# A change to a kernel

A Trainium2 kernel in raw Bass. Each change is traced through the code before it is run; then its result is given, and at the end why.

## The inputs

From the reference program:

~~~python
D_MODEL = 1024
BATCH = 1
SEQ = 256
DEPTH = 2
N_HEADS = 8
N_KV_HEADS = 2
HEAD_DIM = 64
ATTN_WIDTH = N_HEADS * HEAD_DIM
KV_WIDTH = N_KV_HEADS * HEAD_DIM
WINDOW = 128
ROT_DIM = HEAD_DIM // 4
ROPE_THETA = 500000.0
HGRN_HEADS = 4
HGRN_HEAD_DIM = 128
HGRN_WIDTH = HGRN_HEADS * HGRN_HEAD_DIM
CHUNK = 64
NORM_EPS = 1e-6
MASK_VALUE = -1e30
SPLITS = (ATTN_WIDTH, KV_WIDTH, KV_WIDTH, ATTN_WIDTH,
          HGRN_WIDTH, HGRN_WIDTH, HGRN_WIDTH, HGRN_WIDTH,
          D_MODEL, D_MODEL)
IN_WIDTH = 2 * ATTN_WIDTH + 2 * KV_WIDTH + 4 * HGRN_WIDTH + 2 * D_MODEL
N_MIXERS = 2
N_A = (DEPTH + 1) // 2
N_B = DEPTH // 2
A_HEADS = 16
A_QK_DIM = 64
A_V_DIM = 64
A_KV_RANK = 256
IDX_HEADS = 8
IDX_DIM = 64
TOPK_MAX = 256
A_SPLITS = [A_HEADS * A_QK_DIM,
            A_HEADS * A_QK_DIM + A_KV_RANK,
            A_HEADS * A_QK_DIM + A_KV_RANK + IDX_HEADS * IDX_DIM,
            A_HEADS * A_QK_DIM + A_KV_RANK + IDX_HEADS * IDX_DIM + IDX_DIM]
B_HEADS = 8
def setup_inputs(seed=0):
    out = dict(first_inputs(seed))
    for name, value in second_inputs(seed + 1).items():
        if name != "x":
            out[name + "_2"] = value
    return out
def setup_inputs(seed=0):
    import zlib
    import numpy as np
    out = dict(_drawn_inputs(seed))
    spreads = {}
    factors = {'norm_w': 3.656,
     'attn_sinks': 8.0,
     'hgrn_norm_w': 5.477,
     'lb_logits': 8.0,
     'ada_b_2': 3.616,
     'a_kv_norm_2': 8.0,
     'b_subln_2': 8.0}
    for name, (base, spread) in spreads.items():
        noise = np.random.default_rng([zlib.crc32(name.encode()), seed]).standard_normal(out[name].shape)
        drawn = base * np.exp(spread * noise) if base else spread * noise
        out[name] = __import__('jax').numpy.asarray(drawn.astype(out[name].dtype))
    for name, factor in factors.items():
        out[name] = (out[name] * factor).astype(out[name].dtype)
    return out
~~~

## The kernel

This version passes the check below. Parts that the changes do not touch are left out, as marked.

~~~python
from contextlib import ExitStack
import numpy as np
import concourse.bass as bass
from concourse import mybir
ALU = mybir.AluOpType
ACT = mybir.ActivationFunctionType
AX = mybir.AxisListType
F32 = mybir.dt.float32
F32R = mybir.dt.float32r
I32 = mybir.dt.int32
P = 128
T = 256
NT = T // P
D = 1024
KT = D // P
HD = 64
HALF = 512
EPS = 1e-6
LN_EPS = 1e-5
NEG = -1e30
LOWEST = -3e38
TOPK = 64
ALPHA = 4 ** 0.25
LAM_INIT = 0.8 - 0.6 * float(np.exp(-0.3))
RING = 4
PARTS = 3
NBUCKET = 32
DIST = 3 * P - 1
ROPE_HALF = 8
QUAD = 4
LEVELS = 8
CHUNK = 64
ARENA = 65
TURN = float(2 * np.pi)
TURN_PARTS = [6.28125, 0.0019350051879882812, 3.0199159819567e-07]
ROUNDER = 1.5 * 2.0 ** 23
SIN_MAX = 3.1415925
SPAN = 4 * HALF
ADA_ROWS = 32
ADA_GROUPS = [(layer, g) for layer in range(2) for g in range(3)]
# ... lines 41 to 47 stand in the diff
def bucket_onehot():
    edges = list(range(16)) + [int(np.ceil(16 * 8 ** (k / 16) - 1e-9)) for k in range(16)] + [T]
    table = np.zeros((NBUCKET + 1, DIST), np.float32)
    for b in range(NBUCKET):
        table[b, edges[b] + P - 1:edges[b + 1] + P - 1] = 1.0
    table[0, :P - 1] = 1.0
    table[NBUCKET, :P - 1] = NEG
    return table
def build_program(nc, I, out):
    with ExitStack() as ctx:
        def sb(name, shape, dt=F32):
            return ctx.enter_context(nc.sbuf_tensor(name, shape, dt))
        sems = {}
        def S(name):
            if name not in sems:
                sems[name] = ctx.enter_context(nc.semaphore(name))
            return sems[name]
        lin_ps = ctx.enter_context(nc.psum_tensor("lin_ps", [P, 4, HALF], F32))
        tmp_ps = ctx.enter_context(nc.psum_tensor("tmp_ps", [P, 4, HALF], F32))
        ring = sb("ring", [P, RING, 4, HALF])
        x = sb("x", [P, NT, D])
        whi = sb("whi", [P, PARTS, 2, HALF], F32R)
        wlo = sb("wlo", [P, PARTS, 2, HALF], F32R)
        hThi = sb("hThi", [P, KT, T], F32R)
        hTlo = sb("hTlo", [P, KT, T], F32R)
        hbhi = sb("hbhi", [P, 2, QUAD, T], F32R)
        hblo = sb("hblo", [P, 2, QUAD, T], F32R)
        ident = sb("ident", [P, P])
        band = sb("band", [P, T])
        levelmask = sb("levelmask", [P, LEVELS, P])
        chunkmask = sb("chunkmask", [P, 4 * T])
        stackA = sb("stackA", [P, P])
        stackB = sb("stackB", [5 + 8 * KT, P])
        colA = sb("colA", [P, P])
        colB = sb("colB", [P, 5 + 8 * KT])
        fold = sb("fold", [P, KT])
        sinks = sb("sinks", [P, 16])
        lamb = sb("lamb", [P, 4, HD])
        posi = sb("posi", [P, NT], I32)
        posf = sb("posf", [P, NT])
        invf = sb("invf", [P, ROPE_HALF])
        ang = sb("ang", [P, NT, 2, ROPE_HALF])
        angk = sb("angk", [P, NT, 2, ROPE_HALF])
        trig = sb("trig", [P, NT, 2, ROPE_HALF])
        lbw = sb("lbw", [P, 6, 4])
        lams = sb("lams", [P, 8])
        half = sb("half", [P, NT, 8])
        warm = sb("warm", [P, HALF], F32R)
        csil = sb("csil", [P, KT, ADA_ROWS])
        ones = sb("ones", [P, P])
        adaacc = sb("adaacc", [P, HALF])
        modc = sb("modc", [P, 2, 4, KT])
        gmod = sb("gmod", [P, 2, D])
        relT = sb("relT", [NBUCKET + 1, 16])
        lnp = sb("lnp", [P, 2, D])
        st = sb("st", [P, 3, 2, 8])
        bns = sb("bns", [P, NT, 2, 6])
        mv = sb("mv", [P, NT, 2])
        qst = sb("qst", [P, 8, 6, QUAD])
        rden = sb("rden", [P, NT, 16])
        ropet = sb("ropet", [P, 4, 10, ROPE_HALF])
        hs = sb("hs", [P, NT, D])
        iw = sb("iw", [P, NT, 8])
        top8 = sb("top8", [P, 8])
        arena = sb("arena", [P, ARENA * 1024 // 4])
        scratch = nc.dram_tensor("relvec_dram", (16, DIST), F32).ap()
        def at(k, *shape):
            n = int(np.prod(shape))
            v = arena[:, int(k * 1024):int(k * 1024) + n]
            names = " ".join(f"d{j}" for j in range(len(shape)))
            return v if len(shape) == 1 else v.rearrange(
                f"p ({names}) -> p {names}", **{f"d{j}": s for j, s in enumerate(shape)})
        qkv = at(0, NT, 768)
        zs = at(1.5, NT, HALF)
        ga = at(2.5, NT, D)
        gh = at(4.5, NT, D)
        vh = at(6.5, NT, HALF)
        zg = at(7.5, NT, HALF)
        qin = at(8.5, 4, T)
        kin = at(9.5, 4, T)
# ... lines 128 to 162 left out
        def read_of(name):
# ... lines 164 to 166 left out
            half, n = turn_lin[name]
            return S(f"lin_read{half}"), n + 1
# ... lines 169 to 171 left out
        def win(w, c0, n, k0=0):
            return w[k0 * P:(k0 + 4) * P, c0:c0 + n].rearrange("(k p) n -> p k n", p=P)
# ... lines 174 to 176 left out
        def _(pe):
# ... lines 178 to 204 left out
            def reserve(width, *parts):
                reserved.append(len(halves))
                unit(parts, width)
# ... lines 208 to 245 left out
            def open_lin(name, half=None):
                half = 1 - lin_last[0] if half is None else half
                lin_last[0] = half
                n = lin_turns[half]
                lin_turns[half] += 1
                turn_lin[name] = (half, n)
                if n:
                    pe.wait_ge(S(f"lin_read{half}"), n)
                return lin_ps[:, 2 * half:2 * half + 2, :]
# ... lines 255 to 265 left out
            def linear_part(name, w, c0, n, src, k0, kts=KT, k_src=0, half=None,
                            mid=None):
                if k0 == 0:
                    opened[name] = open_lin(name, half)
                ps = opened[name]
                for r, hi, lo in take_halves(n, (slice(0, n), win(w, c0, n, k0))):
# ... lines 272 to 283 left out
            def feat_units(name, ps, w, c0, src):
                for k0 in (0, 4):
                    for r, hi, lo in take_halves(HALF, (slice(0, HALF), win(w, c0, HALF, k0))):
                        operand(k0 + r)
                        for k in range(2):
                            kk = k0 + r + k
                            for c in range(4):
                                cols = slice(c * P, (c + 1) * P)
# ... lines 292 to 295 left out
            def reserve_feat(w, c0):
                for k0 in (0, 4):
                    reserve(HALF, (slice(0, HALF), win(w, c0, HALF, k0)))
# ... lines 299 to 327 left out
            def last_by_tiles(name, ys, w, k0, src, k_src, *names):
                held = []
                for c in range(2):
                    for r, hi, lo in take_halves(HALF, (slice(0, HALF), win(w, c * HALF, HALF, k0))):
# ... lines 332 to 349 left out
            def ada_close(in_lin=False):
                if closed[0] == slabs[0] // KT:
                    return
                n = closed[0]
                closed[0] += 1
                g = ADA_GROUPS[n][1]
                ps = open_tmp(f"adaT{n}")
                wait_read(visits[-1][0])
                for c in range(4):
                    mm = pe.transpose(ps[:, 0, c * P:(c + 1) * P], adaacc[:, c * P:(c + 1) * P], ident[:])
                close_tmp(mm, f"adaT{n}")
                if g in ADA_GATE:
                    ps = open_lin(f"adaG{n}") if in_lin else open_tmp(f"adaG{n}")
                    for h in range(2):
                        row = ADA_ROWS * (ADA_GATE[g][1] + h)
                        mm = pe.matmul(ps[:, h, :], ones[row:row + 1, :], adaacc[row:row + 1, :], start=True, stop=True)
                    if in_lin:
                        mm.then_inc(S("gate_rows"), 1)
                        finished(f"adaG{n}", (S("gate_rows"), bump("gate_rows")))
                    else:
                        close_tmp(mm, f"adaG{n}")
            def ada(n, close=True):
                if close:
                    ada_close()
                name = f"ada{len(visits)}"
                visits.append((name, slabs[0]))
                ps = open_tmp(name)
                for s in range(n):
                    group, k = divmod(slabs[0], KT)
                    slabs[0] += 1
                    layer, g = ADA_GROUPS[group]
                    slot = take((slice(0, HALF), I["ada_w_2"][layer, k * P:(k + 1) * P, g * SPAN:(g + 1) * SPAN]
                                 .rearrange("p (a n) -> p a n", a=4)))
                    for j in range(4):
                        mm = pe.matmul(ps[ADA_ROWS * j:ADA_ROWS * (j + 1), 0, :], csil[:, k, :], slot[:, j, :],
                                       start=(s == 0), stop=(s == n - 1), skip_group_check=True)
                    event = used(mm)
                finished(name, event)
            def attention(name, quads, q, k, v, vw, per, bufs, fills=None, lag=1, half=None,
                          after={}):
# ... lines 390 to 403 left out
                def product(n):
# ... lines 405 to 407 left out
                    if n in (0, 4):
                        product.ps = open_lin(f"{name}o{part}", half ^ part)
# ... lines 410 to 421 left out
                half = 1 - lin_last[0] if half is None else half
                for n in range(len(quads) + lag + 1):
                    if n < len(quads):
                        scores(n)
                    for part in (fills or {}).get(n, ()):
                        part(1 - half)
                    if lag <= n < len(quads) + lag:
                        probabilities(n - lag)
                    if n > lag:
                        product(n - lag - 1)
                    if n in after:
                        after[n]()
# ... lines 434 to 440 left out
            for L in range(2):
                w = I["w_in"][L]
                if L:
                    reserve_feat(w, F0)
                    ada(2, close=False)
# ... lines 446 to 459 left out
                ada(2)
# ... lines 461 to 463 left out
                for lv in range(LEVELS + 1):
# ... lines 465 to 468 left out
                    for n in range(4 if lv == LEVELS else 8):
                        if lv == LEVELS:
                            a, b = left[:, n, 0:P], right[:, n, P:T]
                        else:
                            cut = slice((n % 2) * P, (n % 2) * P + P)
# ... lines 474 to 476 left out
                    if lv in ADA_LEVELS:
                        ada(2)
                    elif lv == 3:
                        ada_close(in_lin=True)
# ... lines 481 to 487 left out
                for h in range(4):
                    cols = slice(h * P, (h + 1) * P)
# ... lines 490 to 494 left out
                def gates(name, first, k0):
                    return lambda half: linear_part(f"f{L}{name}", w, first, HALF, hT, k0, half=half)
                def turn_b(half):
# ... lines 498 to 500 left out
                attention(f"f{L}a", quads_a,
# ... lines 502 to 507 left out
                          half=turn_lin[f"f{L}ho"][0])
                operand_ready(*turned(f"f{L}bT0", 0))
                for c in range(2):
                    linear_tok(f"f{L}uh{c}", I["w_up_hgrn"][L], c * HALF, HALF, hT, kts=4, k_src=4)
# ... lines 512 to 518 left out
                for c in range(2):
                    linear_part(f"f{L}ua{c}", I["w_up_attn"][L], c * HALF, HALF, hT, 0, kts=4,
                                mid=(lambda: merged(0)) if c else None)
                w_out = I["w_out"][L]
# ... lines 523 to 526 left out
                ada(2)
                operand_ready(*turned(f"f{L}mT1", 4))
                last_by_tiles(f"f{L}", [opened[f"f{L}y{c}"] for c in range(2)], w_out, 4, hT, 0)
            def mixed(name, first):
                first()
                if name in ADA_BOUNDARIES:
                    ada(2, close=False)
                spare = turned_by_tiles(name, x, S(f"{name}x"), 0, f"s{int(name[1]) - 1}" if name != "s0" else "f1")
                keep_busy(spare, 4)
                operand_ready(*[(2 * j, (S("mixed_low"), bump("mixed"))) for j in range(4)])
            def output_turned(name, part):
                wait_read(f"{name}o{part}")
                transposes(f"{name}oT{part}", [hs[:, i, k * P:(k + 1) * P]
                                               for k in range(4 * part, 4 * part + 4) for i in range(NT)])
                operand_ready(*turned(f"{name}oT{part}", 4 * part))
            def project(name, w):
                def part(c, k0):
                    linear_part(f"{name}y{c}", w, c * HALF, HALF, hT, k0, half=turn_lin[f"{name}o{c}"][0])
                ada_close()
                part(0, 0)
                output_turned(name, 1)
                part(1, 0)
                last_by_tiles(name, [opened[f"{name}y{c}"] for c in range(2)], w, 4, hT, 4)
            def mlp(name, w1, w2, filled):
# ... lines 551 to 553 left out
                for g in range(groups + 1):
# ... lines 555 to 558 left out
                    if g >= 1:
                        pe.wait_ge(S(f"{name}act"), g)
                        b = (g - 1) % 2
                        hidden_parts = hbhi[:, b], hblo[:, b]
                        if g == groups:
                            last_by_tiles(name, ys, w2, 4 * (g - 1), hidden_parts, 0, f"{name}hb{g - 1}")
                            continue
                        for c in range(2):
                            for r, hi, lo in take_halves(HALF, (slice(0, HALF), win(w2, c * HALF, HALF, 4 * (g - 1)))):
                                for k in range(2):
                                    for i in range(NT):
                                        mm = product_tok(ys[c][:, i, :], hidden_parts, r + k, i,
                                                         hi[:, k, :], lo[:, k, :], g == 1 and r + k == 0, False)
                                half_used(mm, f"{name}y{c}", f"{name}hb{g - 1}")
                    if g in filled:
                        ada(2)
            quads_16 = [(i, 2 * part + g) for part in range(2) for i in range(NT) for g in range(2)]
            w = I["a_w_in_2"][0]
            def latent(k0):
                return 392, (slice(0, T), win(w, 1024, T, k0)), (slice(T, T + 8), win(w, 1856, 8, k0)), \
                    (slice(264, 328), win(w, 1792, HD, k0)), (slice(328, 392), win(w, 1792, HD, k0))
            mixed("s0", lambda: [reserve(*latent(k0)) for k0 in (0, 4)])
            ps = open_lin("s0misc")
            psk = open_tmp("s0ik")
            for k0 in (0, 4):
                for r, hi, lo in take_halves(*latent(k0)):
                    operand(k0 + r)
                    for k in range(2):
                        kk = k0 + r + k
                        for i in range(NT):
                            product_tok(ps[:, i, 0:T + 8], hT, kk, i, hi[:, k, 0:T + 8], lo[:, k, 0:T + 8],
                                        kk == 0, kk == KT - 1)
                        mm = product_feat(psk[:, 0, 0:T], hT, kk, hi[:, k, 264:392], lo[:, k, 264:392],
                                          kk == 0, kk == KT - 1)
                    half_used(mm, "s0misc", "s0ik")
            linear_feat("s0iq", w, 1280, hT)
            ada_close()
            pe.wait_ge(S("s0ckvn"), 1)
            transposes("s0ckvT", [ckv[:, i, r * P:(r + 1) * P] for r in range(2) for i in range(NT)])
            wait_read("s0ik", "s0iq")
            for i in range(NT):
                for g in range(2):
                    W = P * (i + 1)
                    ps = open_tmp(f"s0idx{i}{g}")
                    for j in range(2):
                        for a in range(2):
                            rows = slice(a * HD, (a + 1) * HD)
                            mm = pe.matmul(ps[:, a, j * W:(j + 1) * W], iqT[rows, 2 * g + j, i * P:(i + 1) * P],
                                           ikT[rows, 0:W], start=True, stop=True)
                    close_tmp(mm, f"s0idx{i}{g}")
            for n in range(2):
                linear_feat(f"s0q{n}", w, n * HALF, hT)
            slot = take((slice(0, HALF), I["a_w_uk_2"][0].rearrange("h d r -> (h d) r").rearrange(
                "(k p) r -> p k r", p=P)))
            uk = slot.rearrange("p a b -> p (a b)").rearrange("p (k r) -> p k r", k=KT)
            for r in range(2):
                ps = open_tmp(f"s0wuk{r}").rearrange("p a b -> p (a b)")
                for k in range(KT):
                    mm = pe.transpose(ps[:, k * P:(k + 1) * P], uk[:, k, r * P:(r + 1) * P], ident[:])
                close_tmp(mm, f"s0wuk{r}")
            wait_read("s0ckvT")
            slot = take((0, "wuv"), (1, "wuv"))
            uv = slot.rearrange("p a b -> p (a b)").rearrange("p (r n) -> p r n", r=2)
            for i in range(NT):
                ps = open_lin(f"s0v{i}")
                for c in range(2):
                    for r in range(2):
                        mm = pe.matmul(ps[:, c, :], ckvT[:, r, i * P:(i + 1) * P], uv[:, r, c * HALF:(c + 1) * HALF],
                                       start=(r == 0), stop=(r == 1))
                if i == 0:
                    mm.then_inc(S("s0v0_full"), 1)
                    finished("s0v0", (S("s0v0_full"), 1))
                else:
                    finished("s0v1", used(mm))
            wait_read("s0wuk0", "s0wuk1")
            for h in range(2):
                ps = open_tmp(f"s0k{h}")
                for c in range(4):
                    for r in range(2):
                        mm = pe.matmul(ps[:, c // 2, (c % 2) * T:(c % 2) * T + T],
                                       wukT[:, r, (4 * h + c) * P:(4 * h + c + 1) * P], ckvT[:, r, :],
                                       start=(r == 0), stop=(r == 1))
# ... lines 641 to 649 stand in the diff
            mixed("s2", lambda: reserve_feat(w, 0))
            linear_feat("s2q0", w, 0, hT)
            linear_feat("s2k0", w, D, hT)
            linear_tok("s2v0", w, 2 * D, HALF, hT)
            ada_close()
            wait_read("s2q0", "s2k0")
            def queries(half):
                feat_units("s2q1", open_lin("s2q1", half), w, HALF, hT)
            def keys(half):
                feat_units("s2k1", open_lin("s2k1", half), w, D + HALF, hT)
            def values(k0):
                return lambda half: linear_part("s2v1", w, 2 * D + HALF, HALF, hT, k0, half=half)
            def landed(*names):
                return lambda half: wait_read(*names)
            def slabs_between(n):
                return lambda half: ada(n)
            attention("s2", quads_16, heads(qT), heads(kT),
                      lambda b, head: vv[:, b, head * P:(head + 1) * P], P, 2, (Pq_second, pT_second),
                      {0: [queries], 1: [slabs_between(2), keys], 2: [values(0), landed("s2v0")],
                       3: [values(4), landed("s2q1", "s2k1")],
                       6: [landed("s2v1")], 10: [lambda half: output_turned("s2", 0)]}, lag=2,
                      after={4: lambda: (reserve(HALF, (slice(0, HALF), win(I["b_w_o_2"][0], 0, HALF, 0))), ada(4)),
                             5: lambda: ada(2)})
            project("s2", I["b_w_o_2"][0])
            mlp("s3", I["mlp_w1_2"][1], I["mlp_w2_2"][1], ())
        def full_tmp_of(eng, name):
            eng.wait_ge(*done[name])
            n = turn_tmp[name]
            return tmp_ps[:, 2 * (n % 2):2 * (n % 2) + 2, :]
        def full_lin_of(eng, name):
            eng.wait_ge(*done[name])
            half = turn_lin[name][0]
            return lin_ps[:, 2 * half:2 * half + 2, :]
        def read(ins, name):
            ins.then_inc(read_of(name)[0], 1)
        def flat(v):
            return v.rearrange("p a b -> p (a b)")
        @block.sync
        def _(sp):
            for n, unit in enumerate(units):
                if n == 1:
                    sp.wait_ge(S("x_landed"), 16)
                slot = ring[:, n % RING]
                whole = slot.rearrange("p a b -> p (a b)")
                for h in range(2):
                    if n >= RING:
                        sp.wait_ge(*units[n - RING]["release"][h])
                    for cols, src in unit["parts"]:
                        if isinstance(src, str):
                            if cols != h:
                                continue
                            dst = whole[:, h * D:(h + 1) * D].rearrange("p (h d) -> p h d", h=16)
                            src = I["a_w_uv_2"][0, :, h * P:(h + 1) * P, :].rearrange("h p d -> p h d")
                        elif src.shape[1] == KT:
                            dst = whole[:, h * D:(h + 1) * D].rearrange("p (k r) -> p k r", k=4)
                            src = src[:, 4 * h:4 * h + 4, :]
                        else:
                            dst, src = slot[:, 2 * h:2 * h + 2, cols], src[:, 2 * h:2 * h + 2, :]
                        sp.dma_start(dst, src).then_inc(S(f"w_landed{n % RING}{h}"), 16)
            for i in range(NT):
                for c in range(2):
                    cols = slice(c * HALF, (c + 1) * HALF)
                    sp.wait_ge(S("result"), 2 * i + c + 1)
                    sp.dma_start(out[0, i * P:(i + 1) * P, cols], x[:, i, cols]).then_inc(S("out_written"), 16)
            sp.wait_ge(S("out_written"), 64)
        @block.gpsimd
        def _(pool):
            def step(ins):
                ins.then_inc(S("pool_step"), 1)
                pool.wait_ge(S("pool_step"), bump("pool_step"))
            pool.memset(half[:], -0.5).then_inc(S("half"), 1)
            pool.wait_ge(S("half"), 1)
            step(pool.memset(ident[:], 0.0))
            pool.affine_select(out=ident[:], in_=ident[:], compare_op=ALU.not_equal, fill=1.0, base=0,
                               pattern=[[-1, P]], channel_multiplier=1).then_inc(S("ident"), 1)
            pool.memset(ones[:], 1.0).then_inc(S("ones"), 1)
            step(pool.memset(band[:], 0.0))
            step(pool.affine_select(out=band[:, 0:P], in_=band[:, 0:P], compare_op=ALU.is_gt, fill=NEG, base=0,
                                    pattern=[[1, P]], channel_multiplier=-1))
            pool.affine_select(out=band[:, P:T], in_=band[:, P:T], compare_op=ALU.is_ge, fill=NEG, base=0,
# ... lines 730 to 753 left out
            def rstd(name, v, y, after=None):
                if after:
                    lows(halves_at[after][0] + PARTS, halves_at[after][1])
                pool.wait_ge(S(f"{name}var"), 1)
                power = half[:, :, 0] if len(v.shape) == 2 else half[:, :, 0:v.shape[2]]
                pool.tensor_tensor(y, v, power, ALU.pow).then_inc(S(f"{name}rstd"), 1)
            def tile_rstd(name, applied, variances=mv[:, :, 1]):
                for i, after in enumerate((f"{name}t1", f"{name}y1")):
                    lows(halves_at[after][0] + (1 if i else PARTS), halves_at[after][1])
                    pool.wait_ge(S(f"{name}lnvar"), i + 1)
                    pool.tensor_tensor(st[:, 2, i, 0:1], variances[:, i:i + 1], half[:, i, 0:1], ALU.pow
                                       ).then_inc(S(f"{name}lnrstd"), 1)
                pool.wait_ge(*applied)
            def rotate(L):
                for i, after in enumerate((f"f{L}lv1", f"f{L}lv4")):
                    lows(halves_at[after][0] + 1, halves_at[after][1])
# ... lines 770 to 795 left out
            tile_rstd("s0", (S("s1x"), NT))
            tile_rstd("s1", (S("s2x"), NT))
            for part in range(2):
                cols = slice(4 * part, 4 * part + 4)
# ... lines 800 to 804 left out
        def _(act):
# ... lines 806 to 808 left out
            act.dma_start(x[:], I["x"].rearrange("b (i p) d -> p (b i) d", p=P)).then_inc(S("x_landed"), 16)
            rows = 0
            for v in (I["norm_w"].rearrange("l (k p) -> (l k) p", p=P),
                      I["lb_logits"].rearrange("l (k p) -> (l k) p", p=P),
                      I["ada_b_2"].rearrange("l (k p) -> (l k) p", p=P),
                      I["c_2"].rearrange("b (k p) -> (b k) p", p=P)):
# ... lines 815 to 817 left out
            for v in (I["a_kv_norm_2"].rearrange("l (k p) -> (l k) p", p=P), I["b_subln_2"], I["hgrn_norm_w"],
                      I["ln_g_2"].rearrange("l j (k p) -> (l j k) p", p=P),
                      I["ln_b_2"].rearrange("l j (k p) -> (l j k) p", p=P)):
                act.dma_start(stackB[rows:rows + v.shape[0], :], v).then_inc(S("small_landed"), 16)
                rows += v.shape[0]
            act.dma_start(posi[:], I["positions"].rearrange("b (i p) -> p (b i)", p=P),
                          allow_slow_non_contiguous=True).then_inc(S("posi_landed"), 16)
            act.dma_start(sinks[:], I["attn_sinks"].rearrange("l h -> (l h)").partition_broadcast(P)
                          ).then_inc(S("sinks_landed"), 16)
            act.dma_start(lamb[:].rearrange("p a d -> p (a d)"),
                          I["b_lambda_2"].rearrange("l a d -> (l a d)").partition_broadcast(P)
                          ).then_inc(S("lamb_landed"), 16)
            def gate_bias(layer, j):
                section = (2, 5)[j]
                act.dma_start(gmod[:, j, :], I["ada_b_2"][layer, section * D:(section + 1) * D].partition_broadcast(P)
# ... lines 833 to 880 left out
            def attention(name, quads, per, bufs, sink=False, evacuate={}, behind={}, lag=1, no_lead=()):
                Pq, pT = bufs
                for n in range(len(quads) + lag):
# ... lines 884 to 892 left out
                    if n >= lag:
                        m = n - lag
# ... lines 895 to 902 left out
            act.dma_start(relT[0:NBUCKET, :], I["rel_bias_2"]).then_inc(S("rel_landed"), 16)
            act.dma_start(onehot, I["onehot"]).then_inc(S("rel_landed"), 16)
            act.dma_start(lnp[:, 0, :], I["final_norm_w"].partition_broadcast(P)).then_inc(S("lnp_landed"), 32)
# ... lines 906 to 988 left out
            def mixed(name, layer, j):
                for h in range(2):
                    ps = flat(full_tmp(f"{name}hT{h}"))
                    if name == "s0":
# ... lines 993 to 1002 left out
            def norm_weights(n):
                if n:
                    act.wait_ge(S("affine"), n)
                for k, v in enumerate((I["ln_g_2"], I["ln_b_2"])):
# ... lines 1007 to 1024 left out
            mixed("s0", 0, 0)
# ... lines 1026 to 1061 left out
            attention("s0", quads, QUAD, (Pq_second, pT_second), lag=2, no_lead=tuple(range(10)))
# ... lines 1063 to 1083 left out
            attention("s2", quads, 2, (Pq_second, pT_second),
                      evacuate={1: lambda: projected("q", 1), 2: lambda: projected("k", 1),
                                4: lambda: projected("v", 1), 7: lambda: heads_norm(0)}, lag=2, no_lead=(6, 7, 8, 9))
# ... lines 1087 to 1092 left out
        def _(dve):
# ... lines 1094 to 1126 left out
            def ada_close():
                n = folded[0]
                if visited[0] == 0 or f"adaT{n}" not in done:
                    return
                if visited[0] < len(visits) and visits[visited[0]][1] < KT * (n + 1):
                    return
                folded[0] += 1
                layer, g = ADA_GROUPS[n]
                ps = full_tmp_of(dve, f"adaT{n}")[:, 0, :].rearrange("p (c j r) -> p j c r", c=4, j=4)
                for row, j, offset in ADA_COLS[g]:
                    m = 4 * (4 * g + j)
                    bias = colA[:, 24 + 48 * layer + m:24 + 48 * layer + m + 8].rearrange("p (h c) -> p h c", h=2)
                    ins = dve.scalar_tensor_tensor(modc[:, layer, row, :].rearrange("p (h c) -> p h c", h=2),
                                                   ps[:, j:j + 2, :, 0], offset, bias, ALU.add, ALU.add)
                read(ins, f"adaT{n}")
                if g in ADA_GATE:
                    row = ADA_GATE[g][0]
                    gate = f"adaG{n}"
                    ps = full_lin_of(dve, gate) if gate in turn_lin else full_tmp_of(dve, gate)
                    dve.wait_ge(S(f"gbias_landed{row}"), 16 * (layer + 1))
                    read(dve.scalar_tensor_tensor(gmod[:, row, :], flat(ps), 1.0, gmod[:, row, :], ALU.add, ALU.add),
                         f"adaG{n}")
            def ada(close=True):
                if close:
                    ada_close()
                name, slab = visits[visited[0]]
                ps = full_tmp_of(dve, name)
                if slab % KT == 0:
                    read(dve.tensor_copy(adaacc[:], ps[:, 0, :]), name)
                else:
                    dve.wait_ge(*read_of(visits[visited[0] - 1][0]))
                    read(dve.tensor_tensor(adaacc[:], ps[:, 0, :], adaacc[:], ALU.add), name)
                visited[0] += 1
# ... lines 1160 to 1184 left out
            for L in range(2):
                if L:
                    ada(close=False)
# ... lines 1188 to 1266 left out
                ada()
# ... lines 1268 to 1310 left out
                for lv in range(1, LEVELS + 1):
# ... lines 1312 to 1315 left out
                    if lv - 1 in ADA_LEVELS:
                        ada()
                    if lv == 4:
                        ada_close()
# ... lines 1320 to 1370 left out
                for c in range(2):
                    ps = full_lin_of(dve, f"f{L}uh{c}")
                    cols = slice(c * HALF, (c + 1) * HALF)
# ... lines 1374 to 1376 left out
                for c in range(2):
                    cols = slice(c * HALF, (c + 1) * HALF)
# ... lines 1379 to 1385 left out
                ada()
# ... lines 1387 to 1399 left out
                for i in range(NT):
                    for c in range(2):
                        cols = slice(c * HALF, (c + 1) * HALF)
# ... lines 1403 to 1414 left out
            ada(close=False)
# ... lines 1416 to 1430 left out
            def residual(name, n, after):
# ... lines 1432 to 1441 left out
                def normalised(i):
                    dve.wait_ge(S(f"{name}lnrstd"), i + 1)
                    if n < 3:
                        dve.tensor_scalar(x[:, i, :], x[:, i, :], mv[:, i, 0:1], st[:, 2, i, 0:1], ALU.subtract, ALU.mult
                                          ).then_inc(S(f"{after}x"), 1)
# ... lines 1447 to 1452 left out
                for i in range(NT):
                    for c in range(2):
                        cols = slice(c * HALF, (c + 1) * HALF)
# ... lines 1456 to 1471 left out
                if after in ADA_BOUNDARIES:
                    ada(close=False)
            def affine(n, after):
                dve.wait_ge(S(f"{after}x"), NT)
                dve.wait_ge(S("lnp_landed"), 32 * (n + 2))
                dve.wait_ge(*done[f"{after}hT1"])
# ... lines 1478 to 1482 left out
                ins.then_inc(S("affine"), 1)
                dve.wait_ge(S("affine"), n + 1)
            def mlp(name, n, after, filled):
                mixed(name, n // 2, 1)
                affine(n - 1, name)
                for g in range(8):
                    ps = flat(full_tmp_of(dve, f"{name}u{g}"))
                    h = flat(hidden[g % 2])
                    dve.wait_ge(S(f"{name}relu"), g + 1)
                    read(dve.tensor_tensor(h, ps, h, ALU.mult), f"{name}u{g}")
                    dve.wait_ge(S(f"{name}hbhi"), g + 1)
                    dve.tensor_tensor(flat(hblo[:, g % 2]), h, flat(hbhi[:, g % 2].bitcast(F32)), ALU.subtract
                                      ).then_inc(S(f"{name}act"), 1)
                    if g in filled:
                        ada()
                residual(name, n, after)
            def biased(i, g, a):
                return Mbias[:, 4 * g + a:4 * g + 4:2, 0:P * (i + 1)][:, :, ::-1]
            mixed("s0", 0, 0)
            dve.wait_ge(S("s0css"), 1)
            dve.tensor_scalar(st[:, 1, :, 0], st[:, 0, :, 0], 1.0 / T, LN_EPS, ALU.mult, ALU.add
                              ).then_inc(S("s0cvar"), 1)
            dve.wait_ge(S("s0crstd"), 1)
            for i in range(NT):
                ins = dve.tensor_scalar(ckv[:, i, :], ckv[:, i, :], st[:, 2, i, 0:1], None, ALU.mult)
            ins.then_inc(S("s0ckvn"), 1)
            ada_close()
            ps = flat(full_tmp_of(dve, "s0ckvT"))
            for r in range(2):
                ins = dve.tensor_scalar(ckvT[:, r, :], ps[:, r * T:(r + 1) * T], colB[:, r:r + 1], None, ALU.mult)
            read(ins, "s0ckvT")
            for i in range(NT):
                for g in range(2):
                    n = 2 * i + g
                    W = P * (i + 1)
                    dve.wait_ge(*read_of(f"s0idx{i}{g}"))
                    for s in range(QUAD):
                        head = 4 * g + 2 * (s % 2) + s // 2
                        r, v = Pq_second[n % 2][:, s, 0:W], iw[:, i, head:head + 1]
                        if g == 0 and s == 0:
                            ins = dve.tensor_scalar(isc[:, i, 0:W], r, v, None, ALU.mult)
                        else:
                            ins = dve.scalar_tensor_tensor(isc[:, i, 0:W], r, v, isc[:, i, 0:W], ALU.mult, ALU.add)
                        if s < QUAD - 1:
                            step(ins)
                    ins.then_inc(S("s0idx_used"), 1)
                    dve.wait_ge(S("s0idx_used"), n + 1)
            dve.wait_ge(S("band"), 1)
            for i in range(NT):
                v = isc[:, i, i * P:(i + 1) * P]
                ins = dve.tensor_tensor(v, v, band[:, P:T], ALU.add)
            step(ins)
            for i in range(NT):
                W = P * (i + 1)
                for n in range(TOPK // 8):
                    src = isc if n == 0 else iwk
                    step(dve.max(top8[:], src[:, i, 0:W]))
                    step(dve.match_replace(iwk[:, i, 0:W], top8[:], src[:, i, 0:W], LOWEST))
                step(dve.tensor_tensor(isc[:, i, 0:W], isc[:, i, 0:W], iwk[:, i, 0:W], ALU.is_equal))
                step(dve.tensor_scalar(isc[:, i, 0:W], isc[:, i, 0:W], NEG, None, ALU.mult))
            quads = [(i, 2 * part + g) for part in range(2) for i in range(NT) for g in range(2)]
            dve.wait_ge(S("Mbias"), 16)
            def total_s0(n):
                i, g = quads[n]
                dve.wait_ge(S("s0exp"), n + 1)
                dve.reciprocal(by_slot(rden[:, i, 4 * g:4 * g + 4]), slots(qst[:, n, 2, :])
                               ).then_inc(S("s0prob"), 1)
            def scaled_out(part):
                dve.wait_ge(S("s0prob"), 4 * part + 4)
                ps = full_lin_of(dve, f"s0o{part}")
                for i in range(NT):
                    ins = dve.tensor_tensor(hs[:, i, part * HALF:(part + 1) * HALF].rearrange("p (h d) -> p h d", h=8),
                                            ps[:, i, :].rearrange("p (h d) -> p h d", h=8),
                                            rden[:, i, 8 * part:8 * part + 8].unsqueeze(2).broadcast_to([P, 8, HD]),
                                            ALU.mult)
                read(ins, f"s0o{part}")
            for n, (i, g) in enumerate(quads):
                W = P * (i + 1)
                scores = softmax("s0", n, quads, biased, Pq_second)
                step(dve.tensor_tensor(scores, scores, isc[:, i, 0:W].unsqueeze(1).broadcast_to([P, QUAD, W]), ALU.add))
# ... lines 1563 to 1573 stand in the diff
            mixed("s2", 1, 0)
            affine(1, "s2")
            ada_close()
            def combine(n):
                i, g = quads[n]
                W = P * (i + 1)
                dve.wait_ge(S("s2exp"), n + 1)
                step(dve.reciprocal(qst[:, n, 3, :], qst[:, n, 2, :]))
                step(dve.tensor_scalar(qst[:, n, 3, 2:4], qst[:, n, 3, 2:4], lams[:, 3:4], None, ALU.mult))
                for j in range(2):
                    ins = dve.tensor_scalar(Pq_second[n % 2][:, j, 0:W], Pq_second[n % 2][:, j, 0:W], qst[:, n, 3, j:j + 1],
                                            None, ALU.mult)
                step(ins)
                for j in range(2):
                    ins = dve.scalar_tensor_tensor(Pq_second[n % 2][:, j, 0:W], Pq_second[n % 2][:, 2 + j, 0:W],
                                                   qst[:, n, 3, 2 + j:3 + j], Pq_second[n % 2][:, j, 0:W], ALU.mult, ALU.add)
                ins.then_inc(S("s2prob"), 1)
            def heads_variance(part):
                cols = slice(4 * part, 4 * part + 4)
                dve.wait_ge(S("s2osq"), part + 1)
                step(dve.tensor_reduce(st[:, 0, :, cols], osq[:, :, part * HALF:(part + 1) * HALF].rearrange(
                    "p i (h d) -> p i h d", h=4), AX.X, ALU.add))
                dve.tensor_scalar(st[:, 1, :, cols], st[:, 0, :, cols], 1.0 / P, LN_EPS, ALU.mult, ALU.add
                                  ).then_inc(S(f"s2h{part}var"), 1)
            def heads_scaled(part):
                dve.wait_ge(S(f"s2h{part}rstd"), 1)
                ps = full_lin_of(dve, f"s2o{part}")
                for i in range(NT):
                    ins = dve.tensor_tensor(hs[:, i, part * HALF:(part + 1) * HALF].rearrange("p (h d) -> p h d", h=4),
                                            ps[:, i, :].rearrange("p (h d) -> p h d", h=4),
                                            st[:, 2, i, 4 * part:4 * part + 4].unsqueeze(2).broadcast_to([P, 4, P]),
                                            ALU.mult)
                read(ins, f"s2o{part}")
            for n, (i, g) in enumerate(quads):
                scores = softmax("s2", n, quads, biased, Pq_second)
                maximum("s2", n, g, scores)
                if n >= 1:
                    combine(n - 1)
                if n in (1, 4, 5):
                    ada()
            heads_variance(0)
            combine(7)
            heads_scaled(0)
            low_of("s2oT0", 0, lams[:, 4:5])
            heads_variance(1)
            heads_scaled(1)
            ada_close()
            low_of("s2oT1", 4, lams[:, 4:5])
            residual("s2", 2, "s3")
            mlp("s3", 3, "s4", ())
_INS = ["x", "positions", "norm_w", "w_in", "attn_sinks", "hgrn_norm_w", "w_up_attn", "w_up_hgrn", "w_out",
        "lb_logits", "final_norm_w", "c_2", "rel_bias_2", "ada_w_2", "ada_b_2", "ln_g_2", "ln_b_2", "a_w_in_2",
        "a_kv_norm_2", "a_w_uk_2", "a_w_uv_2", "a_w_o_2", "b_w_in_2", "b_lambda_2", "b_subln_2", "b_w_o_2",
        "mlp_w1_2", "mlp_w2_2"]
def kernel(**inputs):
    import concourse.bacc as _bacc
    from concourse.bass_utils import run_bass_kernel_spmd as _run
    nc = _bacc.Bacc("TRN2", target_bir_lowering=False, num_devices=1)
    arrays, args = {}, {}
    for name in _INS:
        a = np.ascontiguousarray(inputs[name])
        arrays[f"in_{name}"] = a
        args[name] = nc.dram_tensor(f"in_{name}", a.shape, mybir.dt.from_np(a.dtype), kind="ExternalInput").ap()
    onehot = bucket_onehot()
    arrays["onehot_table"] = onehot
    args["onehot"] = nc.dram_tensor("onehot_table", onehot.shape, F32, kind="ExternalInput").ap()
    out = nc.dram_tensor("out_0", (1, T, D), F32, kind="ExternalOutput").ap()
    build_program(nc, args, out)
    r = _run(nc, [arrays], core_ids=[0])
    return r.results[0]["out_0"]
~~~

## The check

Each version is built for the chip and then run in the instruction-level simulator with its race detector on. The run must end, and the outputs must be finite and agree with the reference within bounds. A version can fail by a data race, a semaphore race, a deadlock, NaN or inf, wrong values, a read of memory that it has not written, or a refusal by the build. The simulator fills memory that was never written with NaN and refuses most reads of bytes that still belong to an earlier tile.

## Change 1, to the kernel above

~~~diff
--- before.py
+++ after.py
@@ -41,7 +41,8 @@
 ADA_COLS = {0: ((0, 0, 0.0), (1, 2, 1.0)), 1: ((2, 2, 0.0),), 2: ((3, 0, 1.0),)}
 ADA_GATE = {1: (0, 0), 2: (1, 2)}
 ADA_LEVELS = (2, 4, 6)
-ADA_FILLED = (1, 2, 3, 4, 5, 6)
+ADA_FILLED = (3, 5)
+ADA_QUADS = (1, 3, 5, 7)
 BUSY = {"f0": 14, "f1": 4, "s0": 4, "s1": 8, "s2": 8, "s3": 16}
 ADA_BOUNDARIES = ("s0", "s1", "s2")
 Q0, K0, V0, Z0, QH0, F0, I0, G0, GA0, GH0 = 0, 512, 640, 768, 1280, 1792, 2304, 2816, 3328, 4352
@@ -641,9 +642,12 @@
                 close_tmp(mm, f"s0k{h}")
             wait_read("s0q0", "s0q1", "s0k0", "s0k1", "s0v0", "s0v1")
             heads = (lambda t: lambda g, j, a: t[a * HD:(a + 1) * HD, 2 * g + j, :])
+            for c in range(2):
+                reserve(HALF, (slice(0, HALF), win(I["a_w_o_2"][0], c * HALF, HALF, 0)))
             attention("s0", quads_16, heads(qT), heads(kT),
                       lambda b, head: vv[:, b, head * HD:(head + 1) * HD], HD, QUAD, (Pq_second, pT_second),
-                      {10: [lambda half: output_turned("s0", 0)]}, lag=2)
+                      {10: [lambda half: output_turned("s0", 0)]}, lag=2,
+                      after={n: lambda: ada(2) for n in ADA_QUADS})
             project("s0", I["a_w_o_2"][0])
             mlp("s1", I["mlp_w1_2"][0], I["mlp_w2_2"][0], ADA_FILLED)
             w = I["b_w_in_2"][0]
@@ -1563,11 +1567,14 @@
                 maximum("s0", n, g, scores)
                 if n >= 1:
                     total_s0(n - 1)
+                if n in ADA_QUADS:
+                    ada()
                 if n == 6:
                     scaled_out(0)
             total_s0(7)
             low_of("s0oT0", 0)
             scaled_out(1)
+            ada_close()
             low_of("s0oT1", 4)
             residual("s0", 0, "s1")
             mlp("s1", 1, "s2", ADA_FILLED)
~~~

### Trace

1. The hunks in order.
   - Constants: `ADA_FILLED` shrinks from six entries to `(3, 5)`, and `ADA_QUADS = (1, 3, 5, 7)` is new.
   - PE: two `reserve(HALF, ...)` calls on `a_w_o_2` (columns c=0 and c=1, k0=0) come before `attention("s0")`. They touch `ring`, `whi`/`wlo`, `w_landed*` and the release semaphores. `after` adds `ada(2)` at n=1,3,5,7, touching `tmp_ps`, `ring` and `csil`.
   - DVE: `ada()` at n=1,3,5,7, and `ada_close()` before `low_of("s0oT1", 4)`, touching `adaacc` and `modc`.

2. Is the slab total kept? L=0 takes 10 and L=1 takes 12, making 22. Boundary s0 brings it to 24. The four quad visits reach 32, boundary s1 34, the two filled visits 38, boundary s2 40, and s2 attention adds 2+4+2 for 48. That equals 6 groups times `KT`=8. PE and DVE visit counts agree.

3. Does group 3 close on both sides? PE `ada_close` returns in all four visits, since closed=3 and slabs//8=3 at 24, 26, 28, 30. In `project` it is 32//8=4, so `adaT3` opens. DVE returns while `visits[...][1] < 32`, and then the new `ada_close()` sees slab 32 and folds. The order `s0oT0`, `adaT3`, `s0oT1` is the same on both engines.

4. Can `adaacc` be overwritten too early? Slab 24 takes the `tensor_copy` branch at quad 1. The DVE `ada_close()` before `s0ckvT` has already waited for `adaT2` and `adaG2`. Slab 32 comes after the fold that waited on `adaT3`. The fold writes `modc` layer 1 rows 0 and 1, while s1 uses layer 0. Ordered.

5. Do the DVE visits line up with PE? At n, DVE runs softmax, `maximum`, `total_s0(n-1)` and then `ada()`. PE issues scores(n), probabilities(n-2) and product(n-3) before `after[n]`. `total_s0(n-2)` was issued one trip earlier, so DVE's compute order adds no cycle here.

6. Does the ring keep moving? Call the reserved units N and N+1. The eight slabs are N+2 to N+9: n=1 takes N+2,N+3; n=3 takes N+4,N+5; n=5 takes N+6,N+7; n=7 takes N+8,N+9. The sync queue issues strictly in unit order, and unit n waits `sp.wait_ge(*units[n - RING]["release"][h])` for each half, with `RING = 4`.
   - N+2 and N+3 reuse the slots of N-2 and N-1, consumed before attention.
   - N+4 needs both halves of unit N released.
   - N+5 needs both halves of unit N+1 released.

7. When can the reserved halves be released? A unit is two halves of two k-tiles each, and each half is split into one part of `whi` and `wlo`, shaped `[P, PARTS, 2, HALF]` with `PARTS = 3`. The two reserved units make four halves, H0 to H3. H0, H1 and H2 fill the three parts, which frees unit N and the first half of N+1. H3 needs the part that holds H0, and that part is free only after PE has multiplied with H0. The release bookkeeping is in left-out lines. Yet releasing ring half H3 needs either its split or its use, and both come after H0's use. The look-ahead `lows(halves_at[after][0] + PARTS, ...)` fits the three-part depth.

8. Where is H0 used? In `part(0, 0)` of `project("s0")`, which PE reaches only after the whole attention loop. But the n=3 visit has `take` for N+4 and N+5, and its matmuls read `slot[:, j, :]` for j=0..3, so both halves of N+5 must have landed. The second half of N+5 waits for H3, H3 waits for H0's use, and that use sits behind the n=3 matmul in PE's program order. PE matmuls keep program order by the Trainium skill's TensorE page. The cycle is closed.

9. Does an existing place contradict this? `mixed("s2")` reserves two units, but only `ada(2)` follows before `linear_feat("s2q0")` uses the halves: 2+2 units fit four slots. The s2 attention puts six slabs behind a reservation of one unit, two halves, which fit in three parts and release without PE. Neither has two reserved units with more than two slabs before first use.

10. Weighing: slab counts, closes and `adaacc` ordering hold. The ring cycle is certain on every schedule. PE should stop in the second slab of the n=3 visit, DVE then waits for that visit, and the sync queue stays on the release of N+1's second half. No earlier fault is visible, so a hang is forecast.

Verdict before the run: it deadlocks (chance of passing: 6 in 100).

### Result

The version deadlocked.

~~~text
DeadlockException: Deadlock detected!
simulate(): machine quiescent with 53 timeline(s) still parked — deadlock:
  core 0 I-10813: parked on SemWait { wait: SyncWait { sync_type: semaphore, id: 116, ant_name: Some("w_used"), wait_mode: sem_ge_imm, wait_value: Some(30), wait_reg: None }, receive_overhead_ns: 11 }
  core 0 I-3144: parked on SemWait { wait: SyncWait { sync_type: semaphore, id: 118, ant_name: Some("w_landed31"), wait_mode: sem_ge_imm, wait_value: Some(448), wait_reg: None }, receive_overhead_ns: 29 }
  core 0 I-7305: parked on SemWait { wait: SyncWait { sync_type: semaphore, id: 109, ant_name: Some("low_formed"), wait_mode: sem_ge_imm, wait_value: Some(140), wait_reg: None }, receive_overhead_ns: 0 }
  core 0 I-8103: parked on SemWait { wait: SyncWait { sync_type: semaphore, id: 160, ant_name: Some("high_formed"), wait_mode: sem_ge_imm, wait_value: Some(140), wait_reg: None }, receive_overhead_ns: 35 }
[cut]
~~~

## Why change 1 failed

Another version passed the same check. Against the failing version:

~~~diff
--- before.py
+++ after.py
@@ -642,8 +642,7 @@
                 close_tmp(mm, f"s0k{h}")
             wait_read("s0q0", "s0q1", "s0k0", "s0k1", "s0v0", "s0v1")
             heads = (lambda t: lambda g, j, a: t[a * HD:(a + 1) * HD, 2 * g + j, :])
-            for c in range(2):
-                reserve(HALF, (slice(0, HALF), win(I["a_w_o_2"][0], c * HALF, HALF, 0)))
+            reserve(HALF, (slice(0, HALF), win(I["a_w_o_2"][0], 0, HALF, 0)))
             attention("s0", quads_16, heads(qT), heads(kT),
                       lambda b, head: vv[:, b, head * HD:(head + 1) * HD], HD, QUAD, (Pq_second, pT_second),
                       {10: [lambda half: output_turned("s0", 0)]}, lag=2,
~~~

The cause is two units reserved before `attention("s0")` with eight slabs queued behind them. Call the units N and N+1, four halves H0 to H3. The split buffers hold `PARTS = 3` halves, so H3 cannot be formed until H0 is used, and H0 is used first in `part(0, 0)` of `project`, after the attention loop. The sync queue loads in unit order, each half after `units[n - RING]["release"][h]`. The fourth slab, N+5, reuses N+1's slot, so its second half waits for H3. PE needs that half in the n=3 visit, before `project`.

The message fits. `w_landed31` at 448 is the 28th landing in slot 3, second half. Each part of a unit lands on its own, and a `latent` unit has four parts, so landings are not units. Counting two units per group of up to 512 `w_in` columns (some `take` lines are left out), the two `latent` units are 82 and 83, the reserved units are 94 and 95, and N+5 is unit 99. Unit 99 is the 25th in slot 3, and the three extra landings of unit 83 make 28. It reuses unit 95, which is N+1. Likely PE waits there, DVE waits on `w_used` 30, and the two waits at 140 on `low_formed` and `high_formed` concern H3: by the same count 68 units, 136 halves, come before H0, so H3 is half 140. The message does not name the engines, and the release lines are left out.

The single `reserve(HALF, ...)` of the repair cures this. Its two halves fit in three parts, and N+1 becomes a slab that PE itself consumes. The rule comes from the code: two bounded buffers filled in order, one drained only later in PE's program. The waits are real semaphore waits and the skill's TensorE page keeps matmuls in program order, so a chip would hang too (not run).

The trace in hindsight. The forecast was right. Steps 6 to 8 decided it, and the result fits the place named: the second half of N+5, the second slab of the n=3 visit, which by the count above lies in slot 3. The slab total recounts as 22, 24, 32, 34, 38, 40 and 48. Step 7 rested partly on left-out release lines; the waits on `low_formed` and `high_formed` at 140 support it, since by the count above the 140th half is H3. The passing version keeps the four quad visits, `ADA_FILLED = (3, 5)` and the DVE `ada_close()`, which supports steps 2 to 5. Step 9's contrast with the s2 attention, one reserved unit followed by six slabs, is borne out by the repair, which reserves one unit too.

To carry over. When prefetches are reserved ahead of other users of an in-order ring, count the reserved halves against the split buffers and find where the first is consumed. If one half cannot be split before that point, no load that reuses its slot may be needed earlier in the same engine's program.
